# A change to a kernel

A Trainium2 kernel in raw Bass. Each change is traced through the code before it is run; then its result is given, and at the end why.

## The inputs

From the reference program:

~~~python
D_MODEL = 1024
BATCH = 1
SEQ = 512
DEPTH = 1
HEAD_DIM = 64
ROPE_THETA = 10000.0
EPS = 1e-6
NEG_INF = -1e30
DSW_WINDOWS = (128, 512, 2048)
DSW_DILATIONS = (1, 4, 16)
DSW_GROUPS = 3
DSW_HEADS_PER_GROUP = D_MODEL // 128
DSW_HEADS = DSW_GROUPS * DSW_HEADS_PER_GROUP
DSW_QKV_WIDTH = DSW_HEADS * HEAD_DIM
DSW_OUT_WIDTH = DSW_HEADS_PER_GROUP * HEAD_DIM
DIFF_HEADS = D_MODEL // (2 * HEAD_DIM)
DIFF_QK_WIDTH = DIFF_HEADS * 2 * HEAD_DIM
DIFF_V_WIDTH = DIFF_HEADS * 2 * HEAD_DIM
Q_BLOCK = 128
IN_WIDTHS = (DSW_QKV_WIDTH, DSW_QKV_WIDTH, DSW_QKV_WIDTH, DSW_OUT_WIDTH,
             DIFF_QK_WIDTH, DIFF_QK_WIDTH, DIFF_V_WIDTH, DIFF_V_WIDTH,
             2 * D_MODEL)
IN_WIDTH = sum(IN_WIDTHS)
kernel_name = "hybrid_dilated_diff_attention_block"
_drawn_inputs = setup_inputs
def setup_inputs(seed: int = 0) -> dict:
    key = jax.random.key(seed)
    ks = jax.random.split(key, 20)
    D = D_MODEL
    nrm = jax.random.normal
    x = nrm(ks[0], (BATCH, SEQ, D), jnp.float32)
    c = nrm(ks[1], (BATCH, D), jnp.float32)
    positions = (jnp.arange(SEQ, dtype=jnp.int32)[None, :]
                 + jax.random.randint(ks[2], (BATCH, 1), 0, 1024, dtype=jnp.int32))
    w_ada = nrm(ks[3], (DEPTH, D, 3 * D), jnp.float32) * (0.5 * D ** -0.5)
    b_ada = nrm(ks[4], (DEPTH, 3 * D), jnp.float32) * 0.02
    norm_pre = 1.0 + 0.01 * nrm(ks[5], (DEPTH, D), jnp.float32)
    w_in = nrm(ks[6], (DEPTH, D, IN_WIDTH), jnp.float32) * D ** -0.5
    lambda_q1 = nrm(ks[7], (DEPTH, HEAD_DIM), jnp.float32) * 0.1
    lambda_k1 = nrm(ks[8], (DEPTH, HEAD_DIM), jnp.float32) * 0.1
    lambda_q2 = nrm(ks[9], (DEPTH, HEAD_DIM), jnp.float32) * 0.1
    lambda_k2 = nrm(ks[10], (DEPTH, HEAD_DIM), jnp.float32) * 0.1
    diff_subln = 1.0 + 0.01 * nrm(ks[11], (DEPTH, 2 * HEAD_DIM), jnp.float32)
    w_proj_a = nrm(ks[12], (DEPTH, DSW_OUT_WIDTH, D), jnp.float32) * DSW_OUT_WIDTH ** -0.5
    w_proj_b = nrm(ks[13], (DEPTH, DIFF_V_WIDTH, D), jnp.float32) * DIFF_V_WIDTH ** -0.5
    w_out = nrm(ks[14], (DEPTH, D, D), jnp.float32) * D ** -0.5
    norm_post = 1.0 + 0.01 * nrm(ks[15], (DEPTH, D), jnp.float32)
    return {"x": x, "c": c, "positions": positions, "w_ada": w_ada, "b_ada": b_ada,
            "norm_pre": norm_pre, "w_in": w_in, "lambda_q1": lambda_q1, "lambda_k1": lambda_k1,
            "lambda_q2": lambda_q2, "lambda_k2": lambda_k2, "diff_subln": diff_subln,
            "w_proj_a": w_proj_a, "w_proj_b": w_proj_b, "w_out": w_out, "norm_post": norm_post}
def setup_inputs(seed=0):
    import zlib
    import numpy as np
    out = dict(_drawn_inputs(seed))
    spreads = {}
    factors = {'norm_pre': 8.0,
     'lambda_q1': 63.904,
     'lambda_k1': 64.0,
     'lambda_q2': 32.01,
     'lambda_k2': 49.104,
     'diff_subln': 64.0,
     'norm_post': 47.441}
    for name, (base, spread) in spreads.items():
        noise = np.random.default_rng([zlib.crc32(name.encode()), seed]).standard_normal(out[name].shape)
        drawn = base * np.exp(spread * noise) if base else spread * noise
        out[name] = __import__('jax').numpy.asarray(drawn.astype(out[name].dtype))
    for name, factor in factors.items():
        out[name] = (out[name] * factor).astype(out[name].dtype)
    return out
~~~

## The kernel

This version passes the check below. Parts that the changes do not touch are left out, as marked.

~~~python
from contextlib import ExitStack
import numpy as np
import concourse.bass as bass
from concourse import mybir
from concourse.alu_op_type import AluOpType as ALU
ACT = mybir.ActivationFunctionType
F32 = mybir.dt.float32
F32R = mybir.dt.float32r
BF16 = mybir.dt.bfloat16
I32 = mybir.dt.int32
AX_X = mybir.AxisListType.X
P = 128
D = 1024
S = 512
KT = D // P
NT = S // P
HD = 64
BW = 256
EPS = 1e-6
SCALE = HD ** -0.5
# ... lines 21 to 30 left out
N_WIN, N_DIFF = 6, 4
# ... lines 32 to 36 left out
        self.kind, self.which, self.weights, self.col, self.nk = kind, which, weights, col, nk
# ... lines 38 to 40 left out
        self.kind, self.which = block.kind, block.which
# ... lines 42 to 51 left out
def plan():
# ... lines 53 to 73 left out
    tiles, start_tick, tick = [], [], 0
# ... lines 75 to 82 left out
    tiles[1], tiles[2] = tiles[2], tiles[1]
    tiles[1].u, tiles[2].u = 1, 2
# ... lines 85 to 106 left out
    return blocks, tiles, start_tick, end, t0, steps
def build(nc, x, c, positions, w_ada, b_ada, norm_pre, w_in, lambda_q1, lambda_k1, lambda_q2,
          lambda_k2, diff_subln, w_proj_a, w_proj_b, w_out, norm_post, rope_rows, out):
    blocks, tiles, start_tick, END, T0, steps = plan()
    NB = len(blocks)
    def by_tick(items, at):
        found = {}
        for i in items:
            found.setdefault(at(i), []).append(i)
        return lambda t: found.get(t, [])
    tiles_done = by_tick(tiles, lambda t: t.last)
# ... lines 118 to 131 left out
    vt_at = by_tick([t for t in tiles if t.kind == "vt"], lambda t: free_turn(t.last + (1 if t.j else 2)))
# ... lines 133 to 148 left out
    prep_at = lambda t: prep.get(t, [])
# ... lines 150 to 163 left out
    for t in range(LAST_TICK + 1):
# ... lines 165 to 169 left out
            turned_no["ya", tt] = len(turned_no)
        for i in gate_row_at(t):
            turned_no["gate", i] = len(turned_no)
        for tile in vt_at(t):
# ... lines 174 to 179 stand in the diff
    vt_tiles = [t for t in tiles if t.kind == "vt"]
    tanh_no = ordinals(("zd", "za", "ga", "gb"))
    z_no = ordinals(("zd", "za"))
    g_no = ordinals(("ga", "gb"))
# ... lines 184 to 186 left out
    rope_at = by_tick([t for t in tiles if t.kind in "qk"], rope_tick)
    add_tick = lambda t: rope_tick(t) + (t.u >= 4)
    rope_add_at = by_tick([t for t in tiles if t.kind in "qk"], add_tick)
    rope_lo_at = by_tick([t for t in tiles if t.kind in "qk"], lambda t: add_tick(t) + 1)
    MIXED, n = {}, 0
    for t in tiles:
        if t.kind in "ab":
            MIXED[t.u] = n + 1
            n += 2 if t.kind == "b" else 1
    B_MIXED = {2 * t.which + t.j: MIXED[t.u] + 1 for t in tiles if t.kind == "b"}
    G_DONE = {(t.kind[1], t.which, t.j): g_no[t.u] + 1 for t in tiles if t.kind in ("ga", "gb")}
    Z_DONE = {2 * t.which + t.j: z_no[t.u] + 1 for t in tiles if t.kind == "zd"}
    DIFF_S0 = min(s.s for s in steps if s.group == 3)
    A_FIRST = min(t.b for t in tiles if t.kind == "a")
    B_FIRST = min(t.b for t in tiles if t.kind == "b")
    ROWS_AFTER, n = [], 0
    for stage in range(N_WIN):
# ... lines 204 to 207 left out
    for s in steps:
        COPIED_BEFORE[s.s] = n
        n += bool(s.copies)
    mults_of = {}
    for t in tiles:
        if t.kind in "qk":
            mults_of[t.which] = rope_no[t.u]
    v_of = {t.which: v_no[t.u] for t in tiles if t.kind == "v"}
    vt_of = {t.which: t.u for t in tiles if t.kind == "vt"}
    weights = {"in": w_in[0], "pa": w_proj_a[0], "pb": w_proj_b[0], "out": w_out[0]}
    scratch = nc.dram_tensor("window_rows", (N_WIN, S, OW), F32, kind="Internal").ap()
    trig_rows = nc.dram_tensor("trig_rows", (NT, HD // 2, 3, P), F32, kind="Internal").ap()
    with ExitStack() as ctx:
        def sb(name, shape, dt=F32, on=ctx):
            return on.enter_context(nc.sbuf_tensor(name, shape, dt))
        def sem(name):
            return ctx.enter_context(nc.semaphore(name))
        proj = ctx.enter_context(nc.psum_tensor("proj", [P, 4, S], F32))
# ... lines 226 to 228 left out
        def spare(name):
            scope = ExitStack()
            t = sb(name, [P, 4, BW], F32R, scope)
# ... lines 232 to 235 left out
        raw = sb("raw", [P, RAW, 4, BW])
        w_hi = sb("w_hi", [P, 2, KT, BW], F32R)
        w_lo = sb("w_lo", [P, 2, KT, BW], F32R)
        zd = sb("zd", [P, 8, S])
        scope = ExitStack()
        block2_hi = sb("block2_hi", [P, KT, BW], F32R, scope)
# ... lines 242 to 262 left out
        ada = [sb(f"ada_{ch}", [P, KT, 2, BW], on=begin) for ch in range(N_CH - 1)]
# ... lines 264 to 266 left out
        ada.append(sb("ada_last", [P, KT, 2, BW], on=second))
        first_raw = sb("first_raw", [P, RAW, 4, BW], on=second)
# ... lines 269 to 274 left out
        def stage_tensors(parity, on):
            return {
                "q": [sb(f"q_{w}{parity}", [P, 2, S], F32R, on) for w in ("hi", "lo")],
                "k": [sb(f"k_{w}{parity}", [P, 2, S], F32R, on) for w in ("hi", "lo")],
                "v": sb(f"v_{parity}", [P, NT, 2, BW], F32R, on),
# ... lines 280 to 288 left out
        cos_t = sb("cos_t", [P, S], on=early)
        sin_t = sb("sin_t", [P, S], on=early)
# ... lines 291 to 293 left out
        rope_o = sb("rope_o", [P, S], on=early)
# ... lines 295 to 300 left out
        rows_in = sb("rows_in", [P, N_WIN, OW], on=early)
        merged = sb("merged", [P, S], on=early)
        mstat = sb("mstat", [P, 12, 32], on=early)
        mix_in = sb("mix_in", [P, NT, N_WIN, 8], on=early)
# ... lines 305 to 313 left out
        stage_mem = lambda n: odd if n % 2 else even
# ... lines 315 to 332 left out
        out_stored = [sem(f"out_stored{i}") for i in range(2)]
        const_done = sem("const_done")
        pool_chain = sem("pool_chain")
        h_lo_done = sem("h_lo_done")
        h_lo_pool = sem("h_lo_pool")
# ... lines 338 to 344 stand in the diff
        yd_lo_done = sem("yd_lo_done")
        g_lo_done = sem("g_lo_done")
        act_tanh_c = sem("act_tanh_c")
        act_x_sq = sem("act_x_sq")
        act_sin = sem("act_sin")
# ... lines 350 to 355 left out
        rope_copied = sem("rope_copied")
        rope_hi_done = sem("rope_hi_done")
        v_hi_done = sem("v_hi_done")
# ... lines 359 to 374 left out
        lam_dots = sem("lam_dots")
        silu_done = sem("silu_done")
        first_cos_done = sem("first_cos_done")
        xt_dve = sem("xt_dve")
# ... lines 379 to 385 stand in the diff
        z_done = sem("z_done")
        gate_done = sem("gate_done")
        ab_mixed = sem("ab_mixed")
        max_done = sem("max_done")
# ... lines 390 to 406 left out
        pv_done = sem("pv_done")
# ... lines 408 to 413 left out
        def in_order(dst, tile):
            g = group_of(tile.which)
            if g in (1, 2):
                return [(dst.rearrange("p (c i) -> p i c", c=4),
                         lambda t: t.rearrange("p (i c) -> p i c", c=4))]
            pairs = orders(tile)
            if pairs is None:
                return [(dst, lambda t: t)]
            return [(dst[:, a:b], (lambda t, lo=lo, hi=hi: t[:, lo:hi])) for (a, b), (lo, hi) in pairs]
        def vt_parts(half, tile):
            return stage_mem(tile.which)["v"][:, :, half, tile.j * P:(tile.j + 1) * P]
        def w_place(half):
# ... lines 426 to 428 left out
            if b == 3:
                hi = odd["v"][:].rearrange("p t w e -> p (t w e)")
                lo = odd["k"][1 - h][:].rearrange("p j s -> p (j s)")
                return [w.rearrange("p (k n) -> p k n", k=4) for w in (hi[:, h * 4 * BW:(h + 1) * 4 * BW], lo)]
            if b <= NB:
                return [w[:, b % 2, 4 * h:4 * h + 4, :] for w in (w_hi, w_lo)]
            if b == NB + 1:
                flat = [w[:].rearrange("p m s -> p (m s)") for w in ya]
                return [w[:, h * 4 * BW:(h + 1) * 4 * BW].rearrange("p (k n) -> p k n", k=4) for w in flat]
            flat = [w[:].rearrange("p k s -> p (k s)") for w in (h_hi, h_lo)]
            at = (b - NB - 2) * KT * BW + h * 4 * BW
            return [w[:, at:at + 4 * BW].rearrange("p (k n) -> p k n", k=4) for w in flat]
        PASSES = ((0, 0), (0, 1), (1, 0))
        xt = zd
# ... lines 443 to 445 left out
        def piece_place(kk):
            at = 4 + 2 * (kk % 2)
            return zd[:, at:at + 2, :].rearrange("p a s -> p (a s)")
        def turn_place(k):
            return score[:, k, :] if k < 2 else proj[:, k - 2, :] if k < 6 else turned[:]
# ... lines 451 to 461 left out
                engine.wait_ge(h_lo_done, k + 1 if k < 2 else k - 1)
        def xt_wait(engine, k):
            if k in (4, 5):
                engine.wait_ge(xt_dve, k - 3)
            else:
# ... lines 467 to 476 stand in the diff
        def cos_place(tile):
            n = rope_no[tile.u]
# ... lines 479 to 485 stand in the diff
                engine.wait_ge(first_swapped[n // 2], 64)
            else:
                engine.wait_ge(swapped[n % 4], 64 * (n // 4))
        def den0(s):
# ... lines 490 to 494 left out
        def _(sp):
            ada_rows = w_ada[0].rearrange("(a p) (r n) -> p a r n", p=P, r=3)
            def load_ada(ch, kk):
                sp.dma_start(ada[ch][:, kk, :, :], ada_rows[:, kk, 0:2, ch * BW:(ch + 1) * BW]).then_inc(ada_loaded[ch][kk], 16)
            def load_half(n):
# ... lines 500 to 502 left out
                name, col = (blocks[b].weights, blocks[b].col) if b < NB else ("out", (b - NB) * BW)
                src = weights[name].rearrange("(k p) n -> p k n", p=P)[:, 4 * h:4 * h + 4, col:col + BW]
# ... lines 505 to 531 left out
            for i in range(4):
                for table, a in ((cos_t, 2), (sin_t, i % 2)):
# ... lines 534 to 537 left out
            def swap_heads(tile):
                n = rope_no[tile.u]
                sp.wait_ge(rope_copied, n + 1)
                if n >= 6:
                    sp.wait_ge(rope_done, n - 1)
                at, other = rope_place(tile)
                for i in range(4):
                    j = i ^ 1
                    sp.dma_start(other[32 * i:32 * i + 32, :], at[32 * j:32 * j + 32, :]).then_inc(swapped[n % 4], 16)
            def store_rows(stage):
                sp.wait_ge(sums_copied, 4 * (stage + 1))
                dst = scratch[stage]
                if group_of(stage) == 0:
                    sp.dma_start(dst[HD:S - HD, :].rearrange("(t p) f -> p t f", p=P), rows_out[:, 1:NT, :]).then_inc(rows_stored, 16)
                    sp.dma_start(dst[S - HD:S, :], rows_out[0:HD, 0, :]).then_inc(rows_stored, 16)
                    sp.dma_start(dst[0:HD, :], rows_out[HD:P, 0, :]).then_inc(rows_stored, 16)
                else:
                    sp.dma_start(dst.rearrange("(i c) f -> i c f", c=4), rows_out[:]).then_inc(rows_stored, 16)
            next_half = len(prep_at(-1)) + RAW
            for n in range(6, next_half):
                if n == 9:
                    for pair in range(2):
                        sp.wait_ge(rope_copied, 2 * pair + 2)
                        for i in range(4):
                            j = i ^ 1
                            sp.dma_start(zd[32 * i:32 * i + 32, 4 + 2 * pair:6 + 2 * pair, :],
                                         zd[32 * j:32 * j + 32, 2 * pair:2 * pair + 2, :]).then_inc(first_swapped[pair], 16)
# ... lines 565 to 568 left out
                    if tile.kind in "qk":
# ... lines 570 to 604 left out
            for tt in range(NT):
                for n_h, i in enumerate((1, 0)):
                    sp.wait_ge(out_done, 2 * tt + n_h + 1)
                    sp.dma_start(out[0, tt * P:(tt + 1) * P, i * S:(i + 1) * S],
                                 zd[:, 2 * (2 + tt % 2) + i, :]).then_inc(out_stored[tt % 2], 16)
# ... lines 610 to 614 left out
        def _(pool):
# ... lines 616 to 635 left out
            for tt in range(NT):
                pool.wait_ge(act_x_sq, tt + 1)
                link(nc.gpsimd.tensor_scalar(st[:, 4 + tt:5 + tt], st[:, tt:tt + 1], 1.0 / D, EPS, ALU.mult, ALU.add))
                nc.gpsimd.tensor_tensor(st[:, 8 + tt:9 + tt], st[:, 4 + tt:5 + tt], half_c[:, 0:1], ALU.pow).then_inc(x_pow_done, 1)
            def angles():
                pool.wait_ge(pos_loaded, 16 * (NT + 1))
                ts_, tt_ = nc.gpsimd.tensor_scalar, nc.gpsimd.tensor_tensor
                link(nc.gpsimd.tensor_copy(angle, pos.bitcast(I32)))
                link(ts_(angle, angle, rope_c[:, 0:1], None, ALU.mult))
                link(ts_(turns, angle, float(1 / (2 * np.pi)), ROUND, ALU.mult, ALU.add))
                link(ts_(turns, turns, ROUND, None, ALU.subtract))
                for part in TWO_PI:
                    link(ts_(complement, turns, part, None, ALU.mult))
                    link(tt_(angle, angle, complement, ALU.subtract))
# ... lines 650 to 652 left out
                link(ts_(turns, turns, 1.0, None, ALU.add))
                link(tt_(complement, angle, turns, ALU.mult))
                ts_(complement, complement, -1.0, float(np.pi / 2), ALU.mult, ALU.add).then_inc(angle_done, 1)
# ... lines 656 to 663 left out
            def cut_slice(n, k):
                hi, lo = w_place(halves[n])
                nc.gpsimd.tensor_tensor(lo[:, k, :], raw_place(n)[:, k, :], hi.bitcast(F32)[:, k, :],
                                        ALU.subtract).then_inc(w_lo_done, 1)
# ... lines 668 to 677 left out
            for k in (2, 3):
                pool.wait_ge(h_hi_done, k + 1)
                pool.wait_ge(h_f_done, k + 1)
                nc.gpsimd.tensor_tensor(h_lo[:, k, :], h_f[:, k % 2, :], h_hi[:, k, :].bitcast(F32),
                                        ALU.subtract).then_inc(h_lo_pool, 1)
            for part in FIRST_LO[2:]:
                for n, k in part:
                    pool.wait_ge(w_hi_done, n + 1)
                    cut_slice(n, k)
            for half in prep_at(-1)[6:]:
                cut_lo(half)
# ... lines 689 to 696 stand in the diff
                for s in pv_at(t - 1):
                    if s.last and s.group == 3:
                        n = diff_ends.index(s)
                        y = lambda i: ystat[:, i, :]
# ... lines 701 to 710 left out
                        link(ptt(y(4), y(4), y(7), ALU.add))
                        link(ptt(y(6), y(6), y(2), ALU.mult))
                        link(ptt(y(6), y(6), y(8), ALU.subtract))
# ... lines 714 to 725 left out
                for tt in mix_at(t - 2):
# ... lines 727 to 730 left out
                    link(nc.gpsimd.tensor_tensor(sum_, part(0), part(1), ALU.add))
                    nc.gpsimd.tensor_tensor(sum_, sum_, part(2), ALU.add).then_inc(merged_done, 1)
                if t == ya_split_tick:
                    for m in range(NT):
                        pool.wait_ge(ya_hi_done, m + 1)
                        nc.gpsimd.tensor_tensor(ya[1][:, m, :], za[:, m, :], ya[0][:, m, :].bitcast(F32),
                                                ALU.subtract).then_inc(ya_lo_done, 1)
                for tile in tiles_done(t - 1):
                    if tile.kind == "b":
                        n = 2 * tile.which + tile.j
                        pool.wait_ge(g_hi_done, n + 1)
                        nc.gpsimd.tensor_tensor(g_lo[:, n, :], gates[:, tile.which % 2, tile.j, :],
                                                g_hi[:, n, :].bitcast(F32), ALU.subtract).then_inc(g_lo_done, 1)
            for tile in tiles_done(LAST_TICK):
                if tile.kind == "b":
                    n = 2 * tile.which + tile.j
                    pool.wait_ge(g_hi_done, n + 1)
                    nc.gpsimd.tensor_tensor(g_lo[:, n, :], gates[:, tile.which % 2, tile.j, :],
                                            g_hi[:, n, :].bitcast(F32), ALU.subtract).then_inc(g_lo_done, 1)
# ... lines 750 to 754 left out
        def _(act):
# ... lines 756 to 767 left out
            def cut_hi(half):
# ... lines 769 to 774 left out
                if 4 <= b <= NB:
                    before = max(t.u for t in tiles if t.b == (b - 2 if b != 4 else 0))
                    act.wait_ge(proj_done, before + 1)
                elif b > NB:
                    act.wait_ge(proj_done, max(t.u for t in tiles if t.kind == ("a" if b == NB + 1 else "gb")) + 1)
                nc.scalar.activation(w_place(half)[0], raw_place(n), ACT.Copy).then_inc(w_hi_done, 1)
            for tt in range(2, NT):
                act.wait_ge(x_pow_done, tt + 1)
                nc.scalar.activation(x_in[:, tt, :], x_in[:, tt, :], ACT.Copy,
                                     scale=st[:, 8 + tt:9 + tt]).then_inc(x_norm_act, 1)
            def keep_x(k):
                act.wait_ge(x_turned, k + 1)
                nc.scalar.activation(xt[:, k, :], turn_place(k), ACT.Copy).then_inc(xt_act, 1)
# ... lines 788 to 826 left out
            for k in (6, 7):
                h_round(k)
                h_full(k)
            def rope_copy(tile):
                n = rope_no[tile.u]
# ... lines 832 to 838 stand in the diff
                if tile.which >= 2:
                    act.wait_ge(pv_done, last_step[tile.which - 2] + 1)
                act.wait_ge(rope_done, n + 1)
# ... lines 842 to 848 stand in the diff
                if tile.kind in "ab":
                    return
                act.wait_ge(proj_done, tile.u + 1)
                if tile.kind == "vt":
                    n = vt_no[tile.u]
                    if n >= 2:
                        act.wait_ge(t_filled, turned_no["vt", vt_tiles[n - 2].u] + 1)
                    nc.scalar.activation(head_sums[:, tile.j, :].rearrange("p (c i) -> p c i", c=4),
                                         bank.rearrange("p (i c) -> p c i", c=4), ACT.Copy).then_inc(vt_copied, 1)
                elif tile.kind == "v":
                    if tile.which >= 2:
                        act.wait_ge(pv_done, last_step[tile.which - 2] + 1)
                    dst = stage_mem(tile.which)["v"]
# ... lines 862 to 869 stand in the diff
                    nc.scalar.activation(za[:, 2 * tile.which + tile.j, :], bank, ACT.Tanh, scale=0.5).then_inc(tanh_done, 1)
                else:
                    slot = gates[:, tile.which % 2, 2 * (tile.kind == "gb") + tile.j, :]
                    if tile.which < 2:
                        act.wait_ge(pv_done, last_step[STAGES - 2] + 1)
                        act.wait_ge(rope_lo_done, mults_of[STAGES - 1] + 1)
# ... lines 876 to 878 left out
                    nc.scalar.activation(slot, bank, ACT.Tanh, scale=0.5).then_inc(tanh_done, 1)
# ... lines 880 to 898 left out
            def turned_hi(s):
# ... lines 900 to 902 left out
                nc.scalar.activation(at_hi[:, s.s % 2, :], turned[:], ACT.Copy).then_inc(t_hi_done, 1)
            def vt_hi(tile):
# ... lines 905 to 907 left out
                nc.scalar.activation(vt_parts(0, tile), turned[:].rearrange("p (c e) -> p c e", c=4),
                                     ACT.Copy).then_inc(vt_hi_done, 1)
# ... lines 910 to 917 left out
            def cut_y(n):
                act.wait_ge(t_read, turned_no["y", diff_ends[n].hd] + 1)
                nc.scalar.activation(yd_at(0, n), zd[:, n, :], ACT.Copy).then_inc(yd_hi_done, 1)
            for pair in range(2):
                cut_hi(halves[6 + pair])
                for tile in tiles[2 * pair:2 * pair + 2]:
# ... lines 924 to 927 left out
            for t in range(8, LAST_TICK + 1):
# ... lines 929 to 946 left out
                if t == ya_split_tick:
                    act.wait_ge(pv_done, last_step[STAGES - 2] + 1)
                    act.wait_ge(t_read, turned_no["ya", NT - 1] + 1)
                    act.wait_ge(rope_lo_done, mults_of[STAGES - 1] + 1)
                    for m in range(NT):
                        nc.scalar.activation(ya[0][:, m, :], za[:, m, :], ACT.Copy).then_inc(ya_hi_done, 1)
# ... lines 953 to 960 left out
                for tile in tiles_done(t):
                    if tile.kind == "b":
# ... lines 963 to 967 left out
                        nc.scalar.activation(g_hi[:, n, :], gates[:, tile.which % 2, tile.j, :], ACT.Copy).then_inc(g_hi_done, 1)
# ... lines 969 to 977 left out
        def _(dve):
# ... lines 979 to 983 left out
            tt_ = nc.vector.tensor_tensor
            ts_ = nc.vector.tensor_scalar
            stt = nc.vector.scalar_tensor_tensor
# ... lines 987 to 991 left out
            tt_(silu_c[:, 1, :], silu_c[:, 0, :], cols[:, 0:KT], ALU.mult).then_inc(silu_done, 1)
# ... lines 993 to 997 left out
            def sum_ada(ch, kk):
# ... lines 999 to 1001 left out
                if kk == 0:
                    if ch == 0:
                        dve.wait_ge(silu_done, 1)
                    elif ch == 1:
# ... lines 1006 to 1009 left out
                else:
                    dve.wait_ge(ada_used, KT * ch + kk)
                    ins = stt(out=kept if kk == KT - 1 else total, in0=ada[ch][:, kk, :, :],
                              scalar=silu_c[:, 1, kk:kk + 1], in1=total, op0=ALU.mult, op1=ALU.add)
                ins.then_inc(ada_used, 1)
            def modulate(ch):
                ks = slice(2 * ch, 2 * ch + 2)
                at = lambda first: cols[:, first + 2 * ch:first + 2 * ch + 2]
                dve.wait_ge(mod_done, ch + 1)
                link(tt_(ab[:, 0, ks], sums[:, 4 * ch:4 * ch + 2], at(16), ALU.add))
                link(stt(out=ab[:, 0, ks], in0=ab[:, 0, ks], scalar=1.0, in1=at(32), op0=ALU.add, op1=ALU.mult))
                tt_(ab[:, 1, ks], sums[:, 4 * ch + 2:4 * ch + 4], at(8), ALU.add).then_inc(ab_done, 1)
            def h_rest(k):
                dve.wait_ge(h_hi_done, k + 1)
                dve.wait_ge(h_f_done, k + 1)
                tt_(h_lo[:, k, :], h_f[:, k % 2, :], h_hi[:, k, :].bitcast(F32), ALU.subtract).then_inc(h_lo_done, 1)
# ... lines 1026 to 1061 left out
            def lambda_dots():
                dve.wait_ge(small_loaded, 64)
                for i in range(2):
                    link(nc.vector.tensor_tensor_reduce(out=junk[:, 0:HD], in0=lam_in[:, 2 * i, :], in1=lam_in[:, 2 * i + 1, :],
                                                        scale=1.0, scalar=0.0, op0=ALU.mult, op1=ALU.add,
                                                        accum_out=lam[:, i:i + 1]))
                nc.vector.tensor_copy(lam[:, 6:7], lam[:, 0:1]).then_inc(lam_dots, 1)
            def lambda_end():
                dve.wait_ge(act_lam, 1)
                link(tt_(lam[:, 4:5], lam[:, 2:3], lam[:, 3:4], ALU.subtract))
                link(ts_(lam[:, 5:6], lam[:, 4:5], LAMBDA_INIT, -1.0, ALU.add, ALU.mult))
                link(ts_(cols[:, 41:42], cols[:, 40:41], 1.0 - LAMBDA_INIT, None, ALU.mult))
            def first_cos(tile):
                n = rope_no[tile.u]
                dve.wait_ge(proj_done, tile.u + 1)
# ... lines 1077 to 1099 stand in the diff
                    ins = tt_(dst, view(cos_place(tile)), view(other), ALU.add)
                ins.then_inc(rope_done, 1)
            def rope_cut(tile):
                n = rope_no[tile.u]
                dve.wait_ge(rope_hi_done, n + 1)
# ... lines 1105 to 1120 stand in the diff
                    link(ts_(slot, slot, 0.5, 0.5, ALU.mult, ALU.add))
                    tt_(slot, bank, slot, ALU.mult).then_inc(z_done, 1)
                elif tile.kind in ("ga", "gb"):
                    slot = gates[:, tile.which % 2, 2 * (tile.kind == "gb") + tile.j, :]
                    dve.wait_ge(tanh_done, tanh_no[tile.u] + 1)
                    ts_(slot, slot, 0.5, 0.5, ALU.mult, ALU.add).then_inc(gate_done, 1)
                elif tile.kind in "ab":
# ... lines 1128 to 1130 left out
                    tt_(slot, bank, slot, ALU.mult).then_inc(ab_mixed, 1)
                    if tile.kind == "b":
                        dve.wait_ge(ab_mixed, MIXED[tile.u])
                        first = gates[:, tile.which % 2, tile.j, :]
                        tt_(first, first, slot, ALU.add).then_inc(ab_mixed, 1)
            def out_lo(half):
# ... lines 1137 to 1139 left out
                tt_(lo, raw[:, n % RAW, :, :], hi.bitcast(F32), ALU.subtract).then_inc(out_lo_done, 1)
# ... lines 1141 to 1155 left out
            def join(s):
# ... lines 1157 to 1160 left out
                link(stt(out=d[:, 6:7], in0=den0(s), scalar=lam[:, 5:6], in1=d[:, 4:5], op0=ALU.mult, op1=ALU.mult))
                stt(out=p0, in0=p1, scalar=d[:, 6:7], in1=p0, op0=ALU.mult, op1=ALU.add).then_inc(joined, 1)
            def turned_lo(s):
# ... lines 1164 to 1166 left out
                tt_(at_lo[:, s.s % 2, :], turned[:], at_hi[:, s.s % 2, :].bitcast(F32),
                    ALU.subtract).then_inc(t_read, 1)
            def vt_lo(tile):
                dve.wait_ge(vt_hi_done, vt_no[tile.u] + 1)
                tt_(vt_parts(1, tile), turned[:].rearrange("p (c e) -> p c e", c=4), vt_parts(0, tile).bitcast(F32),
                    ALU.subtract).then_inc(t_read, 1)
            def copy_sums(s):
                dve.wait_ge(pv_done, s.s + 1)
                if s.group == 3:
# ... lines 1176 to 1178 left out
                    at = 2 * P * (s.part % 2)
                    nc.vector.tensor_reduce(head_sums[:, s.hd % 2, s.part * P:(s.part + 1) * P],
                                            sums[:, at:at + 2 * P].rearrange("p (w e) -> p e w", w=2),
                                            AX_X, ALU.add).then_inc(sums_copied, 1)
                elif s.group == 0:
                    nc.vector.tensor_reduce(rows_out[:, 2 * s.part:2 * s.part + 2, (s.head - 1) * HD:(s.head + 1) * HD],
                                            sums[:].rearrange("p (w t e) -> p t e w", w=2, t=2),
                                            AX_X, ALU.add).then_inc(sums_copied, 1)
                else:
                    nc.vector.tensor_reduce(rows_out[:, :, s.head * HD:(s.head + 1) * HD],
                                            sums[:].rearrange("p (t w e) -> p t e w", t=NT, w=2),
                                            AX_X, ALU.add).then_inc(sums_copied, 1)
# ... lines 1191 to 1229 left out
            def gate_merged(tt):
# ... lines 1231 to 1233 left out
                tt_(part, turned[:].rearrange("p (m s) -> p m s", m=NT), part, ALU.mult).then_inc(t_read, 1)
# ... lines 1235 to 1247 left out
            for t in range(8, LAST_TICK + 1):
# ... lines 1249 to 1268 left out
                for kk in piece_at(t):
# ... lines 1270 to 1273 left out
                    else:
                        dve.wait_ge(piece_added, kk)
                        stt(out=gate_row[:], in0=piece, scalar=silu_c[:, 1, kk:kk + 1], in1=gate_row[:],
                            op0=ALU.mult, op1=ALU.add).then_inc(piece_added, 1)
# ... lines 1278 to 1298 left out
                for i in gate_row_at(t):
# ... lines 1300 to 1303 left out
                    tt_(r[:, 0, :], turned[:], r[:, 0, :], ALU.add).then_inc(t_read, 1)
# ... lines 1305 to 1310 left out
                if t > ya_split_tick and n_y < 6:
                    dve.wait_ge(yd_hi_done, n_y + 1)
                    tt_(yd_at(1, n_y), zd[:, n_y, :], yd_at(0, n_y).bitcast(F32), ALU.subtract).then_inc(yd_lo_done, 1)
                    n_y += 1
                for s in y_at(t):
                    if diff_ends.index(s) == 7:
                        for n in (6, 7):
                            dve.wait_ge(yd_hi_done, n + 1)
                            tt_(yd_at(1, n), zd[:, n, :], yd_at(0, n).bitcast(F32), ALU.subtract).then_inc(yd_lo_done, 1)
            dve.wait_ge(yd_lo_done, 8)
            dve.wait_ge(gate_row_done, 1)
            for tt in range(NT):
                if tt >= 2:
                    dve.wait_ge(out_stored[tt % 2], 32)
                for n_h, i in enumerate((1, 0)):
                    dve.wait_ge(out_squares, 2 * tt + n_h + 1)
                    if n_h == 1:
                        link(tt_(st[:, 32 + tt:33 + tt], st[:, 24 + 2 * tt:25 + 2 * tt], st[:, 25 + 2 * tt:26 + 2 * tt], ALU.add))
                        ts_(st[:, 36 + tt:37 + tt], st[:, 32 + tt:33 + tt], 1.0 / D, EPS, ALU.mult, ALU.add).then_inc(out_mean, 1)
# ... lines 1330 to 1334 left out
                for i in (1, 0):
                    at = zd[:, 4 + 2 * (tt % 2) + i, :]
                    stt(out=at, in0=at, scalar=st[:, 40 + tt:41 + tt], in1=zd[:, 2 * (tt % 2) + i, :],
                        op0=ALU.mult, op1=ALU.add).then_inc(out_done, 1)
        @block.tensor
        def _(pe):
            mm = nc.tensor.matmul
            def scores(s):
# ... lines 1343 to 1347 left out
                if s.part == 0 and s.head == 0:
                    pe.wait_ge(rope_lo_done, mults_of[s.stage] + 1)
# ... lines 1350 to 1356 left out
            def twin_scores(s, twin):
                both = (s, twin)
                if s.s == 0:
                    pe.wait_ge(const_done, 2)
                    pe.wait_ge(mask_done, 1)
                    pe.wait_ge(v_lo_done, 4)
                else:
                    pe.wait_ge(exp_done, s.s)
                if s.part == 0:
                    pe.wait_ge(rope_lo_done, mults_of[s.stage] + 1 if s.stage or s.head else 2)
# ... lines 1367 to 1374 left out
                for i in range(n_q):
# ... lines 1376 to 1382 left out
                    for at, key, n_k in keys:
                        for n, (a, b) in enumerate(PASSES):
                            for one in both:
                                ins = mm(score[:, one.s % 2, i * w + at:i * w + at + n_k],
# ... lines 1387 to 1389 left out
                                if n == 2 and i == n_q - 1 and (at, key, n_k) == keys[-1]:
# ... lines 1391 to 1403 left out
            def pv(s):
                pe.wait_ge(t_read, turned_no["step", s.s] + 1)
                if s.head == 0 and s.part == 0:
                    if s.stage in v_of:
                        pe.wait_ge(v_lo_done, v_of[s.stage] + 1)
# ... lines 1409 to 1412 left out
                v = stage_mem(s.stage)["v"]
# ... lines 1414 to 1453 left out
            def gate_sum(i):
                turn_bank(("gate", i))
                pe.wait_ge(piece_added, KT)
                mm(turned[:], ones[:], gate_row[:, i * S:(i + 1) * S], start=True, stop=True).then_inc(t_filled, 1)
# ... lines 1458 to 1465 stand in the diff
                elif old.kind == "v":
                    pe.wait_ge(v_lo_done, v_no[old.u] + 1)
                elif old.kind == "vt":
                    pe.wait_ge(vt_copied, vt_no[old.u] + 1)
                elif old.kind in ("zd", "za"):
                    pe.wait_ge(z_done, z_no[old.u] + 1)
                elif old.kind in ("ga", "gb"):
                    pe.wait_ge(tanh_done, tanh_no[old.u] + 1)
                else:
                    pe.wait_ge(ab_mixed, MIXED[old.u])
            def products(tile, ks):
                nk = tile.block.nk
                for k in ks:
# ... lines 1479 to 1484 left out
                        pe.wait_ge(ya_lo_done, k + 1)
                    for n, (a, b) in enumerate(PASSES):
                        if tile.kind == "v":
                            dst = bank_of(tile)
# ... lines 1489 to 1495 stand in the diff
                            elif tile.kind == "b":
                                right = yd_at(b, k)
                            else:
                                right = (h_hi, h_lo)[b][:, k, :]
                        ins = mm(dst, left, right, start=k == 0 and n == 0, stop=k == nk - 1 and n == 2,
# ... lines 1501 to 1509 left out
            def modulation(ch):
# ... lines 1511 to 1515 left out
                for i, side in enumerate((1, 0)):
                    for k in range(2):
                        at = 4 * ch + 2 * i + k
                        ins = mm(sums[:, at:at + 1], ada[ch][:, 0, side, k * P:(k + 1) * P], ones[:, 0:1],
# ... lines 1520 to 1526 left out
            def first_products(some, k):
                for n, (a, b) in enumerate(((0, 0), (1, 0), (0, 1))):
                    for tile in some:
# ... lines 1530 to 1535 left out
                        elif n == 1:
# ... lines 1537 to 1541 left out
                        ins = mm(bank_of(tile), left, right, start=k == 0 and n == 0 and (tile.kind != "v" or tile.j % 2 == 0),
# ... lines 1543 to 1556 left out
            qk0, v0 = tiles[0:4], tiles[4:8]
# ... lines 1558 to 1598 left out
            def out_products(tt, b, ks):
                col = (b - NB) * BW
                dst = proj[:, 2 * (tt % 2):2 * (tt % 2) + 2, :].rearrange("p a s -> p (a s)")[:, col:col + BW]
# ... lines 1602 to 1612 left out
            for tt in range(NT):
                if tt < 2:
                    pe.wait_ge(ab_mixed, MIXED[len(tiles) - 4 + 2 * tt + 1])
# ... lines 1616 to 1644 left out
~~~

## The check

Each version is built for the chip and then run in the instruction-level simulator with its race detector on. The run must end, and the outputs must be finite and agree with the reference within bounds. A version can fail by a data race, a semaphore race, a deadlock, NaN or inf, wrong values, a read of memory that it has not written, or a refusal by the build. The simulator fills memory that was never written with NaN and refuses most reads of bytes that still belong to an earlier tile.

## Change 1, to the kernel above

~~~diff
--- before.py
+++ after.py
@@ -174,6 +174,15 @@
             turned_no["vt", tile.u] = len(turned_no)
     def ordinals(kinds):
         return {t.u: n for n, t in enumerate(x for x in tiles if x.kind in kinds)}
+    bank_no, bank_before, n = {}, {}, 0
+    for t in tiles:
+        shares = t.kind == "v" and t.which >= N_WIN and t.j % 2
+        n -= bool(shares)
+        bank_no[t.u] = n % 4
+        if not shares:
+            bank_before[t.u] = max([o.u for o in tiles if o.u < t.u and bank_no.get(o.u) == n % 4 and not (o.which == 0 and o.kind == "v")],
+                                   default=None)
+        n += 1
     rope_no = ordinals("qk")
     v_no = ordinals("v")
     vt_no = ordinals(("vt",))
@@ -338,7 +347,7 @@
         x_pow_done = sem("x_pow_done")
         w_lo_done = sem("w_lo_done")
         out_lo_done = sem("out_lo_done")
-        rope_cos_done = sem("rope_cos_done")
+        rope_pool_done = sem("rope_pool_done")
         pow_done = sem("pow_done")
         merged_done = sem("merged_done")
         ya_lo_done = sem("ya_lo_done")
@@ -379,7 +388,7 @@
         x_norm_done = sem("x_norm_done")
         ab_done = sem("ab_done")
         ada_used = sem("ada_used")
-        rope_sin_done = sem("rope_sin_done")
+        rope_dve_done = sem("rope_dve_done")
         rope_done = sem("rope_done")
         rope_lo_done = sem("rope_lo_done")
         v_lo_done = sem("v_lo_done")
@@ -467,10 +476,12 @@
                 engine.wait_ge(xt_act, {6: 1, 2: 2, 7: 3, 3: 4}[k])
         def first_v(i):
             return score[:, i, :].rearrange("p (j e) -> p j e", j=2)
+        def v_pair(tile):
+            return proj[:, bank_no[tile.u], :].rearrange("p (j e) -> p j e", j=2)
         def bank_of(tile):
             if tile.kind == "v" and tile.which == 0:
                 return score[:, tile.j // 2, (tile.j % 2) * BW:(tile.j % 2 + 1) * BW]
-            return proj[:, tile.u % 4, 0:BW] if tile.kind == "v" else proj[:, tile.u % 4, :]
+            return v_pair(tile)[:, tile.j % 2 if tile.which >= N_WIN else 0, :] if tile.kind == "v" else proj[:, bank_no[tile.u], :]
         def rope_place(tile):
             n = rope_no[tile.u]
             return (zd[:, n, :], zd[:, 4 + n, :]) if n < 4 else (rope_x2[:, n % 2, :], rope_s2[:, n % 2, :])
@@ -479,7 +490,7 @@
             return first_cos_x[:, n, :] if n < 4 else rope_place(tile)[0]
         def rope_sum(tile):
             n = rope_no[tile.u]
-            return zd[:, n, :] if n < 4 else rope_o[:]
+            return zd[:, n, :] if n < 4 else bank_of(tile) if tile.which >= N_WIN else rope_o[:]
         def swapped_wait(engine, tile):
             n = rope_no[tile.u]
             if n < 4:
@@ -689,8 +700,11 @@
             for t in range(8, LAST_TICK + 1):
                 for tile in rope_at(t) if t >= 12 else []:
                     swapped_wait(pool, tile)
-                    at = rope_place(tile)[0]
-                    nc.gpsimd.tensor_tensor(at, at, cos_t[:], ALU.mult).then_inc(rope_cos_done, 1)
+                    at, other = rope_place(tile)
+                    if tile.which >= N_WIN:
+                        nc.gpsimd.tensor_tensor(other, other, sin_t[:], ALU.mult).then_inc(rope_pool_done, 1)
+                    else:
+                        nc.gpsimd.tensor_tensor(at, at, cos_t[:], ALU.mult).then_inc(rope_pool_done, 1)
                 for half in prep_at(t):
                     if half[0] < NB:
                         cut_lo(half)
@@ -832,7 +846,7 @@
                 act.wait_ge(proj_done, tile.u + 1)
                 if n >= 6:
                     act.wait_ge(rope_done, n - 1)
-                nc.scalar.activation(rope_place(tile)[0], proj[:, tile.u % 4, :], ACT.Copy,
+                nc.scalar.activation(rope_place(tile)[0], proj[:, bank_no[tile.u], :], ACT.Copy,
                                      scale=SCALE if tile.kind == "q" else 1.0).then_inc(rope_copied, 1)
             def rope_cut(tile):
                 n = rope_no[tile.u]
@@ -842,7 +856,7 @@
                 dst = stage_mem(tile.which)[tile.kind][0]
                 nc.scalar.activation(dst[:, tile.j, :], rope_sum(tile), ACT.Copy).then_inc(rope_hi_done, 1)
             def leave_bank(tile):
-                bank = proj[:, tile.u % 4, :]
+                bank = proj[:, bank_no[tile.u], :]
                 if tile.kind in "qk":
                     rope_copy(tile)
                     return
@@ -862,8 +876,10 @@
                     if tile.which == 0:
                         if tile.j % 2:
                             nc.scalar.activation(dst[:, tile.j - 1:tile.j + 1, 0, :], first_v(tile.j // 2), ACT.Copy).then_inc(v_hi_done, 2)
-                    else:
-                        nc.scalar.activation(dst[:, tile.j, 0, :], bank[:, 0:BW], ACT.Copy).then_inc(v_hi_done, 1)
+                    elif tile.which < N_WIN:
+                        nc.scalar.activation(dst[:, tile.j, 0, :], bank_of(tile), ACT.Copy).then_inc(v_hi_done, 1)
+                    elif tile.j % 2:
+                        nc.scalar.activation(dst[:, tile.j - 1:tile.j + 1, 0, :], v_pair(tile), ACT.Copy).then_inc(v_hi_done, 2)
                 elif tile.kind == "zd":
                     nc.scalar.activation(zd[:, 2 * tile.which + tile.j, :], bank, ACT.Tanh, scale=0.5).then_inc(tanh_done, 1)
                 elif tile.kind == "za":
@@ -1077,23 +1093,32 @@
                 dve.wait_ge(rope_copied, n + 1)
                 if n == 0:
                     dve.wait_ge(trig_loaded, 128)
-                stt(out=cos_place(tile), in0=proj[:, tile.u % 4, :], scalar=SCALE if tile.kind == "q" else 1.0, in1=cos_t[:],
+                stt(out=cos_place(tile), in0=proj[:, bank_no[tile.u], :], scalar=SCALE if tile.kind == "q" else 1.0, in1=cos_t[:],
                     op0=ALU.mult, op1=ALU.mult).then_inc(first_cos_done, 1)
             def rope_turn(tile):
                 n = rope_no[tile.u]
+                if tile.which >= N_WIN:
+                    dve.wait_ge(rope_copied, n + 1)
+                    bank = bank_of(tile)
+                    stt(out=bank, in0=bank, scalar=SCALE if tile.kind == "q" else 1.0, in1=cos_t[:],
+                        op0=ALU.mult, op1=ALU.mult).then_inc(rope_dve_done, 1)
+                    return
                 swapped_wait(dve, tile)
                 if n == 0:
                     dve.wait_ge(trig_loaded, 128)
                 at, other = rope_place(tile)
-                tt_(other, other, sin_t[:], ALU.mult).then_inc(rope_sin_done, 1)
+                tt_(other, other, sin_t[:], ALU.mult).then_inc(rope_dve_done, 1)
             def rope_add(tile):
                 n = rope_no[tile.u]
                 at, other = rope_place(tile)
-                dve.wait_ge(rope_sin_done, n + 1)
+                dve.wait_ge(rope_dve_done, n + 1)
                 if n < 4:
                     dve.wait_ge(first_cos_done, n + 1)
                 else:
-                    dve.wait_ge(rope_cos_done, n - 3)
+                    dve.wait_ge(rope_pool_done, n - 3)
+                if tile.which >= N_WIN:
+                    tt_(rope_sum(tile), bank_of(tile), other, ALU.add).then_inc(rope_done, 1)
+                    return
                 if n > 4:
                     dve.wait_ge(rope_lo_done, n)
                 for dst, view in in_order(rope_sum(tile), tile):
@@ -1105,16 +1130,21 @@
                 hi, lo = stage_mem(tile.which)[tile.kind]
                 tt_(lo[:, tile.j, :], rope_sum(tile), hi[:, tile.j, :].bitcast(F32), ALU.subtract).then_inc(rope_lo_done, 1)
             def leave_bank(tile):
-                bank = proj[:, tile.u % 4, :]
+                bank = proj[:, bank_no[tile.u], :]
                 if tile.kind == "v" and tile.which == 0:
                     if tile.j % 2:
                         dve.wait_ge(v_hi_done, v_no[tile.u] + 1)
                         v = stage_mem(0)["v"][:, tile.j - 1:tile.j + 1, :, :]
                         tt_(v[:, :, 1, :], first_v(tile.j // 2), v[:, :, 0, :].bitcast(F32), ALU.subtract).then_inc(v_lo_done, 2)
-                elif tile.kind == "v":
+                elif tile.kind == "v" and tile.which < N_WIN:
                     dve.wait_ge(v_hi_done, v_no[tile.u] + 1)
                     v = stage_mem(tile.which)["v"]
-                    tt_(v[:, tile.j, 1, :], bank[:, 0:BW], v[:, tile.j, 0, :].bitcast(F32), ALU.subtract).then_inc(v_lo_done, 1)
+                    tt_(v[:, tile.j, 1, :], bank_of(tile), v[:, tile.j, 0, :].bitcast(F32), ALU.subtract).then_inc(v_lo_done, 1)
+                elif tile.kind == "v":
+                    if tile.j % 2:
+                        dve.wait_ge(v_hi_done, v_no[tile.u] + 1)
+                        v = stage_mem(tile.which)["v"][:, tile.j - 1:tile.j + 1, :, :]
+                        tt_(v[:, :, 1, :], v_pair(tile), v[:, :, 0, :].bitcast(F32), ALU.subtract).then_inc(v_lo_done, 2)
                 elif tile.kind in ("zd", "za"):
                     slot = (zd if tile.kind == "zd" else za)[:, 2 * tile.which + tile.j, :]
                     dve.wait_ge(tanh_done, tanh_no[tile.u] + 1)
@@ -1458,8 +1488,12 @@
             def bank_free(u):
                 if u < 8:
                     return
-                old = tiles[u - (8 if u < 12 else 4)]
-                if old.kind in "qk":
+                if u not in bank_before:
+                    return
+                old = tiles[bank_before[u]]
+                if old.kind in "qk" and old.which >= N_WIN:
+                    pe.wait_ge(rope_lo_done, rope_no[old.u] + 1)
+                elif old.kind in "qk":
                     pe.wait_ge(rope_copied, rope_no[old.u] + 1)
                     if old.u < 4:
                         pe.wait_ge(first_cos_done, rope_no[old.u] + 1)
@@ -1489,7 +1523,7 @@
                             left = (h_hi, h_lo)[a][:, k, tile.j * P:(tile.j + 1) * P]
                             right = w[b][:, k % 4, :]
                         else:
-                            dst = proj[:, tile.u % 4, :]
+                            dst = proj[:, bank_no[tile.u], :]
                             left = w[a][:, k % 4, tile.j * P:(tile.j + 1) * P]
                             if tile.kind == "a":
                                 right = ya[b][:, k, :]
~~~

### Trace

1. The hunks in order.
 - Tables: `bank_no`, `bank_before` replace `tile.u % 4`; a v tile with `which >= N_WIN` (6) and odd `j` shares its predecessor's bank.
 - Semaphores renamed: `rope_cos_done` to `rope_pool_done`, `rope_sin_done` to `rope_dve_done`.
 - `v_pair`, `bank_of`: the late v pair occupies the two 256-column halves of one bank of `proj`.
 - `rope_sum`: for late q/k it is the PSUM bank, no longer `rope_o`.
 - Pool rope: late tiles multiply `other` by sin; early ones still `at` by cos.
 - ACT `rope_copy`, `leave_bank`: new bank index; one paired copy for late v, increment 2.
 - DVE: `first_cos`, `rope_turn` (in-place cos on the bank), `rope_add` (in-place sum in the bank), `leave_bank` (paired).
 - PE: `bank_free` uses `bank_before`; late q/k wait on `rope_lo_done`; `products` uses `bank_no`.

2. Bank numbering by hand. For tiles 0 to 3, n is 0..3, banks 0..3. Tiles 4..7 are `v0` (`qk0, v0 = tiles[0:4], tiles[4:8]`), `which == 0`, so not shared; they take n = 4..7, banks 0..3, although their data sits in `score`. Tile 8 gets bank 0; `bank_before[8]` is the maximum earlier u on bank 0 excluding which-0 v, so tile 0. The old formula gave `tiles[8-8]`, also 0. For u = 12 the predecessor is 8, as before. For a late v pair at n = m: even j takes m; then n becomes m+1; odd j subtracts 1, takes bank m, and n returns to m+1. The pair consumes one bank as intended, provided even j comes directly before odd j. The swap `tiles[1], tiles[2] = tiles[2], tiles[1]` touches only block 0. The tile order in `plan` is left out, but `bank` for a shared tile is the preceding number in list order, and the code's `j - 1` slices presume consecutive tiles.

3. Is `bank_before` stored correctly for the tile after a pair? The next tile on that bank finds the maximum u, the odd member. Its kind is "v", so PE waits `v_lo_done >= v_no[odd] + 1`, and that counter is raised by 2 after both halves are read. Counts stay contiguous: stage 0's pairs raise 2, other early v tiles raise by 1, late pairs raise 2. `u not in bank_before` returns for the odd tile, whose even partner already waited. None as a value would need a bank never used before; u >= 8 always has one. Closed.

4. Consumers of the v counters. ACT's even late v does `act.wait_ge(proj_done, tile.u + 1)` and perhaps the `pv_done` wait, then nothing. At odd j it copies `v_pair(tile)`, [P, 2, 256], into `dst[:, j-1:j+1, 0, :]`, [P, 2, 256], shapes equal. DVE waits `v_hi_done >= v_no[odd] + 1`, the value after the +2. `pv` waits `v_lo_done` at `v_of + 1`, the last v tile of the stage, j = 3, odd. No consumer waits on the value of an even late tile except a `bank_free` whose old tile is even, which cannot be the maximum. Closed.

5. PSUM accumulation in a shared bank. The products matmul is
`ins = mm(dst, left, right, start=k == 0 and n == 0, stop=k == nk - 1 and n == 2,`
and it is unchanged. `first_products`, for which-0 v, carries a special term: `start=k == 0 and n == 0 and (tile.kind != "v" or tile.j % 2 == 0)`. There two groups in one bank are open at once, so a second start would clear the first's bits. In `products(tile, ks)`, does the late pair interleave? The signature takes one tile and a range of k. If the even tile finishes all k before the odd tile starts, the odd tile's start clears the bits of the whole bank × quadrants but not the data, as the Trainium skill states for PSUM; the even half's finished sums stay intact. If k ranges of two tiles were interleaved, the even sum would be overwritten. The call sites are in lines left out. However, each tile has its own start tick and `last`, and `tiles_done` follows `t.last`; `proj_done` is awaited as `tile.u + 1`, so tiles complete in list order. Sequential execution is what the `start_tick, tick` accumulation suggests.

6. Bank collision between halves: ACT's copy of a late pair comes only at odd j after `proj_done >= odd + 1`, so PE no longer writes that bank. For even j neither ACT nor DVE touches the bank. This is why the copy is deferred; no reader runs while PE writes the second half.

7. Late rope chain. ACT reads the bank into `rope_place(tile)[0]` and raises `rope_copied`. DVE `rope_turn` waits `rope_copied >= n+1`, then writes the bank in place: ACT's read is complete. SP swaps after `rope_copied`, into `other`. Pool waits `swapped_wait(pool, tile)` then multiplies `other`. DVE's `rope_add` waits `rope_dve_done >= n+1` and `rope_pool_done >= n-3`, then adds bank and `other` into the bank. Pool's guard `if t >= 12` and DVE's order give one increment per tile with n >= 4: n = 4 is the first, value 1. Both counters still advance once per tile. The swap DMA completion is transitively ordered to DVE through Pool. Closed.

8. Is `other` reused safely? For n, SP waits `rope_done >= n-1`, i.e. tile n-2's add is finished; `other` of slot n%2 was last read there. `at` of late tiles is now read only by the swap DMAs. ACT overwrites `at` for tile n after `rope_done >= n-1`; tile n-2's add waited for Pool, which waited for the swap. Closed.

9. `rope_sum` in the bank: ACT's `rope_cut` waits `rope_done >= n+1`, reads the bank, raises `rope_hi_done`; DVE's `rope_cut` reads the bank and raises `rope_lo_done`. PE's reuse waits `rope_lo_done >= rope_no + 1`, after every reader. Does the early return skip `rope_lo_done >= n`? That wait guarded `rope_o`; late sums do not use it. For the first late tile nothing of `rope_o` is written. `in_order` is skipped too: for which >= 6 the groups 1 and 2 do not apply, since 6 windows fill groups 0 to 2, and `group_of` 3 is natural order. `orders(tile)` is unseen, but `s.group == 3` marks the differential stages.

10. Operands: `stt` has `in0` from PSUM, `in1=cos_t` in SBUF; the add has one PSUM input and one SBUF; the subtract has one PSUM and `hi` in SBUF. Outputs to PSUM are F32, 4 bytes. Pool touches only `other` and `sin_t`, both SBUF. Legal. `sin_t` and `cos_t` are still read-only.

11. Deadlock question: PE now holds back until `rope_lo_done` of the tile four banks earlier. `rope_tick(t)` is left out. `rope_add_at` is `rope_tick + (u >= 4)` and `rope_lo_at` one tick later; copying happens near `t.last + 1`. A q/k block pair gives consecutive tiles; late q and k of a stage are four tiles on four banks, followed by four v tiles on two banks. If tile u's low cut is at tick T and the successor's first product falls at tick X, PE deadlocks only if DVE at or before that cut waits, directly or through another engine, for PE work at or after X. With the successor four banks on, sharing stretches this distance in tiles when a v pair lies between. Each tile spans one or more ticks by `start_tick`/`last`, so a cut a few ticks after the end most likely falls before the successor's first product. The exact ticks are not printed.

12. Other bank users: `piece_place` uses `zd`; `turn_place` and `out_products` use `proj` explicitly. `out_products` takes banks `2*(tt%2)` and the next, guarded by `MIXED[len(tiles) - 4 + 2*tt + 1]`. The old scheme placed the last four tiles at `u % 4`. Late pairs: N_DIFF 4 stages with four v tiles each would save 2 banks per stage, 8 in total, or 2 tiles per stage (j of 0..1 in a BW-wide block of 128-column q/k; v has j 0..3), so the shift is 8, a multiple of 4. With total bank numbers congruent mod 4, the last four tiles keep their former banks and `out_products`' guards stay right.

13. Weighing. The riskiest new access is DVE's in-place sum in the bank; `pe.wait_ge(rope_lo_done, rope_no[old.u] + 1)` closes it. The pair start flag closes by sequential tiles. Residual risk is a deadlock from the longer bank hold, or interleaved v products in unseen calls. The forecast is a pass.

Verdict before the run: it passes the check (chance of passing: 72 in 100).

### Result

The version passed the check.

## Why change 1 passed

A near version failed with a data race:

~~~text
PsumBankConflict: PSUM bank conflict (core 0): Activation READ(proj) and the earlier PE WRITE(proj) both use PSUM bank 0, partitions 0-31, and nothing orders them: the earlier instruction is PE instruction #2070 and engine Activation is only synchronized with PE instructions through #2050.
Prior Instruction I-7384 :  PE Matmult out=[dt.float32@proj_set+256:[[2048, 128], [1, 256]]] in=[dt.float32r@w_lo_set+1536:[[4096, 128], [1, 256]], dt.float32r@h_hi_set+3200:[[4096, 128], [1, 128]]] start_tensor_calc=False stop_tensor_calc=False tile_size=(128, 128) tile_position=(0, 0) 
[cut]
~~~

From that version to this one:

~~~diff
--- before.py
+++ after.py
@@ -477,8 +477,10 @@
         def first_v(i):
             return score[:, i, :].rearrange("p (j e) -> p j e", j=2)
+        def v_pair(tile):
+            return proj[:, bank_no[tile.u], :].rearrange("p (j e) -> p j e", j=2)
         def bank_of(tile):
             if tile.kind == "v" and tile.which == 0:
                 return score[:, tile.j // 2, (tile.j % 2) * BW:(tile.j % 2 + 1) * BW]
-            return proj[:, bank_no[tile.u], (tile.j % 2) * BW:(tile.j % 2 + 1) * BW] if tile.kind == "v" else proj[:, bank_no[tile.u], :]
+            return v_pair(tile)[:, tile.j % 2 if tile.which >= N_WIN else 0, :] if tile.kind == "v" else proj[:, bank_no[tile.u], :]
         def rope_place(tile):
             n = rope_no[tile.u]
@@ -875,6 +877,8 @@
                         if tile.j % 2:
                             nc.scalar.activation(dst[:, tile.j - 1:tile.j + 1, 0, :], first_v(tile.j // 2), ACT.Copy).then_inc(v_hi_done, 2)
-                    else:
+                    elif tile.which < N_WIN:
                         nc.scalar.activation(dst[:, tile.j, 0, :], bank_of(tile), ACT.Copy).then_inc(v_hi_done, 1)
+                    elif tile.j % 2:
+                        nc.scalar.activation(dst[:, tile.j - 1:tile.j + 1, 0, :], v_pair(tile), ACT.Copy).then_inc(v_hi_done, 2)
                 elif tile.kind == "zd":
                     nc.scalar.activation(zd[:, 2 * tile.which + tile.j, :], bank, ACT.Tanh, scale=0.5).then_inc(tanh_done, 1)
@@ -1133,8 +1137,13 @@
                         v = stage_mem(0)["v"][:, tile.j - 1:tile.j + 1, :, :]
                         tt_(v[:, :, 1, :], first_v(tile.j // 2), v[:, :, 0, :].bitcast(F32), ALU.subtract).then_inc(v_lo_done, 2)
-                elif tile.kind == "v":
+                elif tile.kind == "v" and tile.which < N_WIN:
                     dve.wait_ge(v_hi_done, v_no[tile.u] + 1)
                     v = stage_mem(tile.which)["v"]
                     tt_(v[:, tile.j, 1, :], bank_of(tile), v[:, tile.j, 0, :].bitcast(F32), ALU.subtract).then_inc(v_lo_done, 1)
+                elif tile.kind == "v":
+                    if tile.j % 2:
+                        dve.wait_ge(v_hi_done, v_no[tile.u] + 1)
+                        v = stage_mem(tile.which)["v"][:, tile.j - 1:tile.j + 1, :, :]
+                        tt_(v[:, :, 1, :], v_pair(tile), v[:, :, 0, :].bitcast(F32), ALU.subtract).then_inc(v_lo_done, 2)
                 elif tile.kind in ("zd", "za"):
                     slot = (zd if tile.kind == "zd" else za)[:, 2 * tile.which + tile.j, :]
~~~

The place most easily broken is the bank that two late v tiles now share. While PE fills the odd half (columns 256 to 511), nothing may read the even half: the Trainium skill states that two engines on one PSUM bank and the same quadrant collide even at disjoint columns. The rule comes from that page and from the message.

`elif tile.j % 2:` in ACT's `leave_bank` keeps it right. For a late even tile no copy is issued. At the odd tile, after `act.wait_ge(proj_done, tile.u + 1)`, one activation reads both halves. DVE's branch waits for `v_hi_done` and also reads only at odd `j`. The bank's next user waits for `v_lo_done` of the odd tile.

The near version had a plain `else:` that copied each half through `bank_of(tile)` after its own tile. Its message shows a PE write at `proj_set+256`, 256 columns wide, in bank 0, and an Activation read synchronized only through PE #2050, against #2070. The pair is likely the even tile's copy against the odd tile's matmuls; the read's columns are cut. Its DVE subtract per half had the same exposure, not run as a separate failure.

On a chip. No chip run of this version is shown, and a pass in the simulator leaves that open.

The trace in hindsight. Step 6 decided it: "for even j neither ACT nor DVE touches the bank" names the very overlap the near version hit. Step 4's counts hold: +2 at odd `j`, with the consumers waiting for the values of odd tiles.

Steps resting on left-out lines include 2 (tile order, and the swap "touches only block 0", doubtful because `tiles[0:4]` holds q and k, two tiles each), 5 (calls of `products`), 7 (DVE's order), 9 (`orders`), 11 (ticks) and 12 (tile list). Step 12's saving of 2 banks in each of 4 stages, 8 in all, recounts.

The pass settles, for the simulator, the doubts on deadlock and on interleaved v products.

To carry over. When two matmul tiles are packed into halves of one PSUM bank, check that every ACT or DVE read of either half waits for the last PE write to the whole bank, or that PE waits for that read before it writes the other half, since disjoint columns do not prevent a conflict.
